# A change to a kernel

A Trainium2 kernel in raw Bass. Each change is traced through the code before it is run; then its result is given, and at the end why.

## The inputs

From the reference program:

~~~python
D_MODEL = 1024
BATCH = 1
SEQ = 1024
DEPTH = 2
DEC_BATCH = 8
DEC_SEQ = 8
PAST_LEN = 256
PAGE_SIZE = 128
N_A_LAYERS = DEPTH // 2
N_B_LAYERS = DEPTH - N_A_LAYERS
D_FF = 4 * D_MODEL
EPS = 1e-6
A_HEADS = 8
A_DK = D_MODEL // A_HEADS
A_DV = D_MODEL // A_HEADS
A_QK_W = A_HEADS * A_DK
A_V_W = A_HEADS * A_DV
A_CONV = 4
A_CHUNK = 64
A_CONV_W = 2 * A_QK_W + A_V_W
A_IN_W = A_CONV_W + A_V_W + 2 * A_HEADS
B_HEADS = 8
B_HD = D_MODEL // (2 * B_HEADS)
B_QK_W = B_HEADS * 2 * B_HD
B_V_W = B_HEADS * 2 * B_HD
ROPE_THETA = 500000.0
ROT_DIM = B_HD // 4
Q_BLOCK = 128
kernel_name = "yoco_gdn_diffattn_step"
~~~

The reference program's inputs, by name, type and shape:

~~~text
x_prompt: float32 [1, 1024, 1024]
x_sample: float32 [8, 8, 1024]
cache_k: float32 [20, 128, 8, 2, 64]
cache_v: float32 [20, 128, 8, 128]
page_table: int32 [8, 2]
state_delta: float32 [1, 8, 8, 128, 128]
state_conv: float32 [1, 8, 3, 3072]
ln_mix: float32 [2, 1024]
ln_mlp: float32 [2, 1024]
w_up: float32 [2, 1024, 4096]
w_down: float32 [2, 4096, 1024]
w_in_a: float32 [1, 1024, 4112]
conv_a: float32 [1, 4, 3072]
a_log: float32 [1, 8]
dt_bias: float32 [1, 8]
o_norm_a: float32 [1, 128]
w_out_a: float32 [1, 1024, 1024]
ln_kv: float32 [1024]
w_kv: float32 [1024, 2048]
k_norm: float32 [64]
w_q_b: float32 [1, 1024, 1024]
q_norm_b: float32 [1, 64]
lam_q1: float32 [1, 64]
lam_k1: float32 [1, 64]
lam_q2: float32 [1, 64]
lam_k2: float32 [1, 64]
subln_b: float32 [1, 128]
w_out_b: float32 [1, 1024, 1024]
~~~

## The kernel

This version passes the check below. Parts that the changes do not touch are left out, as marked.

~~~python
import math
import numpy as np
import concourse.bass as bass
from concourse import mybir
F32 = mybir.dt.float32
F32R = mybir.dt.float32r
BF16 = mybir.dt.bfloat16
I32 = mybir.dt.int32
ALU = mybir.AluOpType
ACT = mybir.ActivationFunctionType
AX = mybir.AxisListType
ds = bass.ds
P = 128
# ... lines 14 to 16 left out
NB, NQ = 8, 8
NS = NB * NQ
T = SEQ + NS
GRP = 364
TP = 3 * GRP
# ... lines 22 to 32 left out
B_HD = 64
ROT = B_HD // 4
# ... lines 35 to 39 left out
NEG = -1e30
def causal_mask():
    j, i = np.arange(P)[:, None], np.arange(P)[None, :]
    prompt = (i >= j).astype(np.float32)
    sample = ((i >= j) & (i // NQ == j // NQ)).astype(np.float32)
    return np.stack([prompt, prompt, prompt, sample], 1)
def level_masks():
    j, i = np.arange(P)[:, None], np.arange(P)[None, :]
    out = []
    for l in range(LV):
        b = 1 << l
        out.append(-((i // (2 * b) == j // (2 * b)) & (i % (2 * b) >= b) & (j % (2 * b) < b)).astype(np.float32))
    return np.stack(out, 1)
def rope_tables():
    pos = np.concatenate([np.arange(SEQ), np.tile(PAST + np.arange(NQ), NB), np.zeros(TP - T)]).astype(np.float32)
    inv = (np.float32(THETA) ** (-np.arange(0, ROT, 2, dtype=np.float32) / np.float32(ROT))).astype(np.float32)
    ang = inv[:, None] * pos[None, :]
    cos, sin = np.ones((P, TP), np.float32), np.zeros((P, TP), np.float32)
    for m in range(2):
        for half in range(2):
            r = slice(m * B_HD + half * ROT // 2, m * B_HD + (half + 1) * ROT // 2)
            cos[r], sin[r] = np.cos(ang), np.sin(ang)
    return np.stack([cos, sin], 1)
def rope_swap():
    r = np.zeros((P, P), np.float32)
    for m in range(2):
        for a in range(ROT // 2):
            one, two = m * B_HD + a, m * B_HD + ROT // 2 + a
# ... lines 68 to 71 left out
    def __init__(self, nc, name, per=1):
        self.sem, self.per = nc.alloc_semaphore(name), per
    def at(self, i, k=None):
        v = i * self.per + (self.per if k is None else k)
        return max(v, 0) if isinstance(v, int) else v
class Slab:
    def __init__(self, n0, per=0, j=0):
# ... lines 79 to 81 left out
        self.half = n0 // 2 + (per // 2) * j
def Next(s):
    n0, per, j = s.args
    return Slab(n0 + 1, per, j)
def program(nc, x_prompt, x_sample, cache_k, cache_v, page_table, state_delta, state_conv,
# ... lines 87 to 92 left out
    class Region:
        def __init__(self, at):
            self.at = at
        def tensor(self, name, shape, dt=F32):
            size = int(np.prod(shape[1:])) * (2 if dt == BF16 else 4)
            t = nc.alloc_sbuf_tensor_at(name, shape, dt, offset=base + self.at)
            self.at += (size + 31) // 32 * 32
            assert self.at <= top, (name, self.at, top)
            return t
    mem = Region(0)
# ... lines 103 to 119 left out
    PS = nc.alloc_psum_tensor("ps", [P, 8, 512], F32)
# ... lines 121 to 131 left out
    def scale_slab(pool, s, g):
        pool.wait_ge(w_dma[s.slot], 16 * s.half + 16)
# ... lines 134 to 146 left out
    def slab_products(s, bank, xh, xl, ks, chunks, cols=None, first=True, last=True):
        for k in ks:
            for t, (w, x) in enumerate(((WH, xh), (WH, xl), (WL, xh))):
# ... lines 150 to 161 left out
    mem = Region(work_at)
# ... lines 163 to 166 left out
    LROW = mem.tensor("lam_row", [1, 2, 2, B_HD])
    LPROD = mem.tensor("lam_prod", [1, 2, B_HD])
# ... lines 169 to 172 left out
    keep = Region(top - 12288)
# ... lines 174 to 204 left out
    def start_sync(sp):
        def const(dst, a, name):
            sp.dma_start(dst, nc.inline_tensor(np.ascontiguousarray(a), name).ap()).then_inc(c_in, 16)
        const(IDENT[:, :], np.eye(P, dtype=np.float32), "c_ident")
        xs = x_sample.rearrange("b q d -> (b q) d")
        for t in range(U):
            if t == 4:
                const(ONES[:, :], np.ones((P, P), np.float32), "c_ones")
                rows = [(0, ln_mix[0]), (8, ln_mix[1]), (16, ln_mlp[0]), (24, ln_mlp[1]), (32, ln_kv)]
                for r, v in rows:
# ... lines 215 to 217 left out
                for m in range(2):
                    c = slice(m * B_HD, (m + 1) * B_HD)
# ... lines 220 to 223 left out
                for n, v in enumerate((lam_q1, lam_k1, lam_q2, lam_k2)):
# ... lines 225 to 227 left out
                const(BM[:, :], np.repeat(np.eye(NB, dtype=np.float32), NQ, 0), "c_batch")
# ... lines 229 to 267 left out
    def start_scalar(act):
        exp_ln_set()
        for t in range(U):
# ... lines 271 to 279 left out
            for half in range(2):
                ins = nc.scalar.activation(XH[:, 4 * half:4 * half + 4, t * P:t * P + w],
                                           PS[:, b + half, :].rearrange("p (k c) -> p k c", k=4)[:, :, 0:w], ACT.Copy)
# ... lines 283 to 294 left out
    def start_vector(dve):
# ... lines 296 to 301 left out
        for t in range(U):
# ... lines 303 to 309 left out
            for half in range(2):
                c = (slice(None), slice(4 * half, 4 * half + 4), slice(t * P, t * P + w))
                ins = nc.vector.tensor_tensor(XL[c], PS[:, b + half, :].rearrange("p (k c) -> p k c", k=4)[:, :, 0:w],
# ... lines 313 to 323 left out
    mem = Region(work_at)
    RP = [mem.tensor(f"conv_in_prompt{i}", [P, TAPS - 1 + SEQ]) for i in range(2)]
    RS = [mem.tensor(f"conv_in_sample{i}", [P, NB, TAPS - 1 + NQ]) for i in range(2)]
# ... lines 327 to 350 left out
    SB8 = Region(a_lt).tensor("state_sample", [P, NB, P])
    SQ = Region(a_at).tensor("squares", [P, TP])
    EC = Region(a_t).tensor("exp_cg", [P, UW])
    WT = Region(a_t).tensor("w_t", [P, U, P])
    DT = Region(a_u).tensor("decay_t", [P, UW])
    KBT = Region(a_y).tensor("k_beta_t", [P, UW])
    UZ = Region(a_y).tensor("u_by_batch", [NS, NB, P])
    RN = Region(a_k).tensor("head_rstd", [P, TP])
    mem = Region(a_lt)
# ... lines 360 to 375 left out
    def gates_sync(sp):
# ... lines 377 to 382 left out
        bo = np.kron(np.eye(P // NQ), np.ones((NQ, NQ))).astype(np.float32)
        sp.dma_start(BO8[:, :], nc.inline_tensor(bo, "c_batch_ones").ap()).then_inc(gp, 16)
        bm = np.zeros((P, NB), np.float32)
        bm[:NS] = np.repeat(np.eye(NB, dtype=np.float32), NQ, 0)
# ... lines 387 to 392 left out
    def gates_tensor(pe):
# ... lines 394 to 396 left out
        for k in range(KC):
            for t, (w, x) in enumerate(((WBH, XH), (WBH, XL), (WBL, XH))):
# ... lines 399 to 534 left out
    def cols(u, n=1):
        return slice(u * P, (u + n) * P)
# ... lines 537 to 540 left out
    def b3(bank, n=3):
# ... lines 542 to 610 left out
    def delta_levels_tensor(pe, h):
        def half(r):
# ... lines 613 to 639 left out
        for r in range(NR):
            half(r)
# ... lines 642 to 672 left out
    def scan_sample_u(pe, h):
# ... lines 674 to 677 left out
        for b in range(NB):
            nc.tensor.matmul(PS[:, 3, b * NQ:(b + 1) * NQ], SB8[:, b, :], WT[:, last, b * NQ:(b + 1) * NQ],
                             start=(b == 0), stop=False, skip_group_check=True)
        mm = nc.tensor.matmul(PS[:, 3, 0:NS], VB[:, last, :], UI[:, last, 0:NS], start=False, stop=True,
                              skip_group_check=True)
        mm.then_inc(d_pu.sem, 1)
    def scan_sample_o(pe, h):
# ... lines 685 to 688 left out
        for b in range(NB):
            nc.tensor.matmul(PS[:, 3, b * NQ:(b + 1) * NQ], SB8[:, b, :],
                             QD[:, last * P + b * NQ:last * P + (b + 1) * NQ],
                             start=(b == 0), stop=False, skip_group_check=True)
        pe.wait_ge(d_uc.sem, d_uc.at(h))
        mm = nc.tensor.matmul(PS[:, 3, 0:NS], U8[:, :], ATT[0:NS, last, 0:NS], start=False, stop=True,
                              skip_group_check=True)
        mm.then_inc(d_po.sem, 1)
    def scan_sample_state(pe, h):
# ... lines 698 to 700 left out
        for half in range(2):
            mm = nc.tensor.matmul(PS[:, 5 - half, :], KD[0:NS, last, :], UZ[:, 4 * half:4 * half + 4, :],
# ... lines 703 to 850 left out
    def delta_main_vector(dve, h):
# ... lines 852 to 861 left out
        for G in range(NG):
            c = slice(G * GW, (G + 1) * GW)
# ... lines 864 to 896 left out
    def state_vector(dve, h, t):
# ... lines 898 to 908 left out
        for half in range(2):
            b = slice(4 * half, 4 * half + 4)
            nc.vector.tensor_tensor(SB8[:, b, :], SB8[:, b, :], PS[:, 5 - half, :].rearrange("p (b c) -> p b c", b=4),
                                    ALU.add).then_inc(d_st.sem, 1)
    def conv_tap(dve, h, g, s, w):
# ... lines 914 to 921 left out
        for out, src in ((QKV[s][:, 0:SEQ], RP[s % 2][:, w:w + SEQ]),
                         (QKV[s][:, SEQ:T].rearrange("p (b q) -> p b q", b=NB), RS[s % 2][:, :, w:w + NQ])):
# ... lines 924 to 928 left out
    def evacuate(dve, g, s):
# ... lines 930 to 946 left out
        nc.vector.tensor_tensor(q[:, :, o:o + NQ], PS[:, 2, r:r + NS].rearrange("p (b q) -> p b q", b=NB),
# ... lines 948 to 952 left out
        nc.vector.tensor_copy(TAIL[:, s, o:o + NB * o].rearrange("p (b w) -> p b w", b=NB),
                              q[:, :, NQ:NQ + o]).then_inc(a_ev.sem, 1)
# ... lines 955 to 1094 left out
    mem = Region(mix_at)
    OL = mem.tensor("mix_lo", [P, H, TP], F32R)
    mem = Region(mix_at)
    HID0 = [mem.tensor(f"hidden0_{n}", [P, 4, TP], F32R) for n in ("hi", "lo")]
    mem = Region(work_at)
# ... lines 1100 to 1104 left out
    YT = Region(work_at).tensor("y_rows", [P, 2, D])
    mem = Region(work_at)
    HID1 = [mem.tensor(f"hidden1_{n}", [P, 4, TP], F32R) for n in ("hi", "lo")]
    HID = [HID0, HID1]
    def flat(ap):
        return ap.rearrange("p a c -> p (a c)")
    def chunk(t, m):
        return t[:, m, :] if isinstance(m, int) else flat(t[:, ds(m, 1), :])
# ... lines 1113 to 1136 left out
        def tensor(self, pe):
            def body(j):
                for s in range(2):
                    n = self.slab(j, s)
                    pe.wait_ge(w_lo.sem, w_lo.at(n.n))
                    pe.wait_ge(self.free.sem, self.free.at(2 * j + s - 2))
                    for k in range(KC):
                        if isinstance(j, int) and s == 0:
                            pe.wait_ge(self.lo.sem, self.lo.at(k))
                        mm = slab_products(n, 3 * s, OH, OL, [k], KC)
                    mm.then_inc(w_used.sem, 1)
            body(0)
            with pe.Fori(1, KC // 2) as j:
                body(j)
# ... lines 1151 to 1202 left out
    class Mlp:
        def __init__(self, name, nb, layer, gain_col, before, next_gain, last):
            self.nb, self.layer, self.gain, self.next_gain, self.last = nb, layer, gain_col, next_gain, last
            self.before = before
            self.half = Steps(nc, name + "_down_half")
# ... lines 1208 to 1219 left out
        def steps(self, part, j):
            if part == "head":
                order, n, o, u, d, per = [("up", 0, 0)], 0, 0, 0, 0, (0, 0, 0, 0)
            elif part == "loop":
# ... lines 1224 to 1236 left out
            after = [x[0] for x in out[1:]] + ["next" if part == "tail" else "up"]
            return [(*x, a) for x, a in zip(out, after)]
        def run(self, eng, body):
            def part(name, j):
                for x in self.steps(name, j):
                    body(name, *x)
            part("head", 0)
            with eng.Fori(0, 3) as j:
                part("loop", j)
            part("tail", 0)
# ... lines 1247 to 1255 left out
        def sync(self, sp):
            def body(part, kind, g, par, s, n, o, op, u, up, d, after):
                if part != "head" or s >= 2:
                    self.load(sp, kind, g, s, n)
            self.run(sp, body)
        def tensor(self, pe):
            def body(part, kind, g, par, s, n, o, op, u, up, d, after):
                first = part == "head" and s == 0
                pe.wait_ge(w_lo.sem, w_lo.at(n.n))
                if kind == "up":
                    pe.wait_ge(self.free.sem, self.free.at(o - 2))
                    for k in range(KC):
                        if first:
                            self.before.x_ready(pe, k)
                        mm = slab_products(n, 3 * op, XH, XL, [k], KC)
                    mm.then_inc(w_used.sem, 1)
                    if first:
                        pe.wait_ge(self.before.sums.sem, self.before.sums.at(KC - 1))
                        for c in range(3):
                            if c == 2:
                                pe.wait_ge(self.rs.sem, self.rs.at(0, 1))
                            nc.tensor.matmul(PS[:, 6 + c % 2, 0:GRP], ONES[:, :], SQA[:, c * GRP:(c + 1) * GRP],
                                             start=True, stop=True).then_inc(self.ss.sem, 1)
                    return
                if s == 0:
                    pe.wait_ge(self.lo.sem, self.lo.at(4 * g + 3))
                for a in range(2):
                    pe.wait_ge(self.free.sem, self.free.at(o + a - 2))
                    mm = slab_products(n, 3 * ((op + a) % 2), HID[par][0], HID[par][1], range(4), 4,
                                       cols=slice(a * P, (a + 1) * P))
                    mm.then_inc(self.half.sem if a == 0 else w_used.sem, 1)
            self.run(pe, body)
        def scalar(self, act):
            def body(part, kind, g, par, s, n, o, op, u, up, d, after):
                if after != "next" or not self.last:
                    hi_slab(act, Next(n))
                if part == "head" and s == 0:
# ... lines 1293 to 1305 left out
                elif part == "tail" and g == 7 and not self.last:
# ... lines 1307 to 1313 left out
        def vector(self, dve):
            def body(part, kind, g, par, s, n, o, op, u, up, d, after):
                if after != "next" or not self.last:
                    lo_slab(dve, Next(n))
                if kind == "up":
                    dve.wait_ge(w_used.sem, w_used.at(n.n))
                    if part == "head" and s == 0:
# ... lines 1321 to 1325 left out
                for a in range(2):
                    m = 2 * s + a
                    if a == 0:
                        dve.wait_ge(self.half.sem, self.half.at(d))
                    else:
                        dve.wait_ge(w_used.sem, w_used.at(n.n))
                    if s == 0 and a == 0:
                        dve.wait_ge(self.free.sem, self.free.at(o, 0))
                    nc.vector.tensor_tensor(grouped(ACC[:, m, :]), banks(3 * ((op + a) % 2)), grouped(ACC[:, m, :]),
                                            ALU.add).then_inc(self.free.sem, 1)
                    if part == "tail" and g == 7 and not self.last:
                        if m == 0:
                            dve.wait_ge(self.rs.sem, self.rs.at(0))
                            nc.vector.memset(SQA[:, :], 0.0).then_inc(self.zero.sem, 1)
                        dve.wait_ge(self.xh.sem, self.xh.at(m))
                        nc.vector.tensor_tensor(XL[:, m, :], ACC[:, m, :], XH[:, m, :].bitcast(F32), ALU.subtract
                                                ).then_inc(self.xl.sem, 1)
            self.run(dve, body)
        def gpsimd(self, pool):
            def body(part, kind, g, par, s, n, o, op, u, up, d, after):
                if after != "next":
                    scale_slab(pool, Next(n), self.gain if after == "up" else None)
                elif not self.last:
                    scale_slab(pool, Next(n), self.next_gain)
                if kind == "up":
                    pool.wait_ge(self.hid.sem, self.hid.at(u))
                    nc.gpsimd.tensor_tensor(HID[par][1][:, s, :], TMP[up][:, :], HID[par][0][:, s, :].bitcast(F32),
                                            ALU.subtract).then_inc(self.lo.sem, 1)
                elif part == "tail" and g == 7 and not self.last:
                    for a in range(2):
                        m = 2 * s + a
                        pool.wait_ge(self.zero.sem, self.zero.at(0))
                        pool.wait_ge(self.sq.sem, self.sq.at(m))
                        pool.wait_ge(self.sums.sem, self.sums.at(m, 0))
                        nc.gpsimd.tensor_tensor(SQA[:, :], SQA[:, :], SQT[:, :], ALU.add).then_inc(self.sums.sem, 1)
            self.run(pool, body)
    N_OUT_A, N_MLP0, N_ATT, N_OUT_B, N_MLP1 = 32, 40, 104, 128, 136
    def delta_done(e):
        e.wait_ge(o_mu.sem, o_mu.at(H - 1))
        e.wait_ge(d_so, 32 * H)
        e.wait_ge(a_to, 32 * H)
    proj_a = Proj("out_a", N_OUT_A, w_out_a[0], delta_done, G_MLP0)
    mlp0 = Mlp("mlp0", N_MLP0, 0, G_MLP0, proj_a, G_KV, False)
    def att_done(e):
        e.wait_ge(b_mi.sem, b_mi.at(H - 1))
        e.wait_ge(b_ko, 32 * H)
        e.wait_ge(b_vo, 32 * H)
    proj_b = Proj("out_b", N_OUT_B, w_out_b[0], att_done, G_MLP1)
    mlp1 = Mlp("mlp1", N_MLP1, 1, G_MLP1, proj_b, None, True)
    mem = Region(work_at)
    COS = mem.tensor("rope_cos", [P, TP])
    SIN = mem.tensor("rope_sin", [P, TP])
    kq_at = mem.at
    KQ = [mem.tensor(f"{n}_roped", [P, TP]) for n in "kq"]
    RB = [mem.tensor(f"kqv_raw{i}", [P, TP]) for i in range(2)]
    sq_at = mem.at
    SQB = mem.tensor("kq_squared", [P, TP])
    RNB = mem.tensor("kq_rstd", [P, TP])
    SWS = Region(sq_at).tensor("swapped_sin", [P, TP])
    VT = mem.tensor("v_token", [P, U, P])
    KTM = mem.tensor("k_token", [P, U, P])
    PB = [mem.tensor(f"probs{i}", [P, 2, SEQ]) for i in range(1)]
    probs1_at = mem.at
    PB.append(mem.tensor("probs1", [P, 2, SEQ]))
    PT = [mem.tensor(f"probs_t{i}", [P, SEQ // P, P]) for i in range(2)]
    CP = mem.tensor("cache_pages", [P, NB * NPG, P])
    QZ = mem.tensor("q_by_batch", [P, NB * P + P])
    QF = mem.tensor("q_all_batches", [P, P])
    SPB = mem.tensor("sample_probs", [P, PAST + NS])
    CM = mem.tensor("combine", [P, NS])
    STK = mem.tensor("stacked_ident", [P, NS])
    PTS = mem.tensor("sample_probs_t", [P, 3, NS])
    OTB = [mem.tensor(f"o_tile{i}", [P, P]) for i in range(2)]
    SQO = [mem.tensor(f"o_tile_squared{i}", [P, P]) for i in range(2)]
    RNO = [mem.tensor(f"o_tile_rstd{i}", [P, P]) for i in range(2)]
# ... lines 1401 to 1412 stand in the diff
    b_sum = Steps(nc, "att_sum", 3)
    b_rs = Steps(nc, "att_rstd", 4)
    b_ct = Steps(nc, "att_constants_made")
    b_ev = Steps(nc, "kqv_out", 3)
    b_sq = Steps(nc, "kq_squares")
    b_pe = Steps(nc, "kq_sums", 3)
    b_ln = Steps(nc, "kq_rstd_steps", 4)
    b_nm = Steps(nc, "kq_normed")
    b_sw = Steps(nc, "kq_swapped", 3)
    b_t1 = Steps(nc, "kq_swapped_sin", 3)
    b_rp = Steps(nc, "kq_rope", 2)
    b_kin = nc.alloc_semaphore("cache_k_in")
    b_vin = nc.alloc_semaphore("cache_v_in")
    b_pt = Steps(nc, "cache_k_transposed", 4)
    b_pc = Steps(nc, "cache_k_copied", 4)
    b_kt = Steps(nc, "k_to_token", 3)
    b_kc = Steps(nc, "k_token_copied", 3)
    b_vt = Steps(nc, "v_to_token", 3)
    b_vc = Steps(nc, "v_token_copied", 3)
    b_ko = nc.alloc_semaphore("k_out")
    b_vo = nc.alloc_semaphore("v_out")
    b_qz = Steps(nc, "q_by_batch_made")
    b_ss = Steps(nc, "sample_scores")
    b_sv = Steps(nc, "sample_softmax", 5)
    b_se = Steps(nc, "sample_exp")
    b_sa = Steps(nc, "sample_combined")
    b_sc = Steps(nc, "sample_combined_copied")
    b_s = Steps(nc, "scores", 2 * NT)
    b_mx = Steps(nc, "score_max", 4 * NT)
    b_ex = Steps(nc, "score_exp", 2 * NT)
    b_av = Steps(nc, "probs_combined", 4 * NT)
    b_tt = Steps(nc, "probs_transposed", NT)
    b_tc = Steps(nc, "probs_t_copied", NT)
    b_pv = Steps(nc, "att_out", NT + 1)
    b_oc = Steps(nc, "att_out_copied", 2 * NT + 2)
# ... lines 1448 to 1454 stand in the diff
    def outputs_of_step(i):
        if i == 0:
            return []
        return [i - 1] if i <= SAMPLE_AT else [SAMPLE_AT, i] if i == SAMPLE_AT + 1 else [i]
    def att_slab(j, a, s):
        return Slab(N_ATT + 6 * j + 3 * a + s) if isinstance(j, int) else Slab(N_ATT + 3 * a + s, 6, j)
    def att_load(sp, j, a, s):
        src = w_q_b[0] if s == 1 else w_kv
        off = a * P + (D if s == 2 else 0)
        load_slab(sp, att_slab(j, a, s), src[:, ds(j * 2 * P + off, P)].rearrange("(k p) c -> p k c", p=P))
    def att_first_loads(sp):
        for s in range(2):
            att_load(sp, 0, 0, s)
    def over_heads(eng, body):
        body(0, 0, False)
        body(0, 1, False)
        with eng.Fori(1, H // 2 - 1) as j:
            body(j, 0, False)
            body(j, 1, False)
        body(H // 2 - 1, 0, False)
        body(H // 2 - 1, 1, True)
    def att_sync(sp):
# ... lines 1477 to 1487 stand in the diff
                             (STK[:, :], np.concatenate([np.eye(NS)] * 2), "c_stack"),
                             (MASKF[:, :], mask, "c_masks")):
            sp.dma_start(dst, nc.inline_tensor(np.ascontiguousarray(a.astype(np.float32)), name).ap()).then_inc(b_in, 16)
        sp.dma_start(PGT[:, :], page_table.rearrange("b n -> (b n)").rearrange("(a n) -> a n", a=1)).then_inc(b_in, 16)
        sp.wait_ge(b_in, 16 * 7)
        def page(n):
            return ds(sp.value_load(PGT[0:1, n:n + 1], min_val=0, max_val=cache_k.shape[0] - 1), 1)
        def body(j, a, last):
            h = 2 * j + a
            att_load(sp, j, a, 2)
            for n in range(NB * NPG):
                number = page(n)
                if n == 0:
                    sp.wait_ge(b_pv.sem, b_pv.at(h - 1, SAMPLE_AT + 1))
                sp.dma_start(CP[:, n, :], cache_k[number, :, ds(h, 1), :, :].rearrange(
                    "a t b m d -> (a t b) (m d)")).then_inc(b_kin, 16)
            if last:
                proj_b.first_loads(sp)
            else:
                for s in range(2):
                    att_load(sp, j + a, 1 - a, s)
            for n in range(NB * NPG):
                number = page(n)
                if n == 0:
                    sp.wait_ge(b_pt.sem, b_pt.at(h))
                elif n == NB * NPG - 1:
                    sp.wait_ge(b_kc.sem, b_kc.at(h))
                sp.dma_start(CP[:, n, :], cache_v[number, :, ds(h, 1), :].rearrange(
                    "a t b d -> (a t b) d")).then_inc(b_vin, 16)
            cols_h = ds(h * P, P)
            sp.dma_start(k_prompt[0].rearrange("t h m d -> t (h m d)")[:, cols_h].rearrange("(u p) c -> p u c", p=P),
                         KTM[:, 0:NT, :]).then_inc(b_ko, 16)
            sp.dma_start(k_sample.rearrange("b q h m d -> (b q) (h m d)")[:, cols_h], KTM[0:NS, NT, :]).then_inc(b_ko, 16)
            sp.wait_ge(b_vc.sem, b_vc.at(h))
            sp.dma_start(v_prompt[0].rearrange("t h d -> t (h d)")[:, cols_h].rearrange("(u p) c -> p u c", p=P),
                         VT[:, 0:NT, :]).then_inc(b_vo, 16)
            sp.dma_start(v_sample.rearrange("b q h d -> (b q) (h d)")[:, cols_h], VT[0:NS, NT, :]).then_inc(b_vo, 16)
        over_heads(sp, body)
    def map_rows(m):
        return slice(m * B_HD, (m + 1) * B_HD)
    def kq_sums(pe, i):
        for c in range(3):
            if c == 0:
                pe.wait_ge(b_sq.sem, b_sq.at(i))
            if c == 2:
                pe.wait_ge(b_ln.sem, b_ln.at(i, 1))
            nc.tensor.matmul(PS[:, 6 + c % 2, 0:GRP], BO64[:, :], SQB[:, c * GRP:(c + 1) * GRP],
                             start=True, stop=True).then_inc(b_pe.sem, 1)
    def kq_swaps(pe, s, i):
        for c in range(3):
            if c == 0:
                pe.wait_ge(b_nm.sem, b_nm.at(i))
            if c == 2:
                pe.wait_ge(b_t1.sem, b_t1.at(i, 1))
            nc.tensor.matmul(PS[:, 6 + c % 2, 0:GRP], SWAP[:, :], RB[s][:, c * GRP:(c + 1) * GRP],
                             start=True, stop=True).then_inc(b_sw.sem, 1)
    def score_bank(i, m):
        return 2 * m + (i % 2 if i < 4 else 0)
    def score_row(i, m):
        b = score_bank(i, m)
# ... lines 1548 to 1569 stand in the diff
            pe.wait_ge(b_tc.sem, b_tc.at(h, i))
        else:
            pe.wait_ge(b_sc.sem, b_sc.at(h))
        for t in range(i + 1):
            mm = nc.tensor.transpose(PS[:, 4 + t // 4, (t % 4) * P:(t % 4 + 1) * P], PB[i % 2][:, 0, t * P:(t + 1) * P],
                                     IDENT[:, :])
        mm.then_inc(b_tt.sem, 1)
    def values(pe, h, p):
        i = out_tile(p)
        if p > 0:
            pe.wait_ge(b_oc.sem, b_oc.at(h, 2 * p))
        if i < NT:
            pe.wait_ge(b_tc.sem, b_tc.at(h, i + 1))
            for t in range(i + 1):
                mm = nc.tensor.matmul(PS[:, 6, 0:P], VT[:, t, :], PT[i % 2][:, t, :], start=(t == 0), stop=(t == i))
        else:
            pe.wait_ge(b_vin, 16 * NB * NPG * (h + 1))
            for n in range(NB * NPG):
                b = n // NPG
                nc.tensor.matmul(PS[:, 6, b * NQ:(b + 1) * NQ], CP[:, n, :], PTS[:, n % NPG, b * NQ:(b + 1) * NQ],
                                 start=(n == 0), stop=False, skip_group_check=True)
            mm = nc.tensor.matmul(PS[:, 6, 0:NS], VT[0:NS, NT, :], PTS[0:NS, 2, :], start=False, stop=True,
                                  skip_group_check=True)
        mm.then_inc(b_pv.sem, 1)
    def out_sum(pe, h, p):
        pe.wait_ge(b_oc.sem, b_oc.at(h, 2 * p + 2))
        if p > 0:
            pe.wait_ge(b_on.sem, b_on.at(h, 2 * p - 1))
        w = tile_width(out_tile(p))
        nc.tensor.matmul(PS[:, 7, 0:w], ONES[:, :], SQO[p % 2][:, 0:w], start=True, stop=True).then_inc(b_os.sem, 1)
    def att_tensor(pe):
        pe.wait_ge(mlp0.free.sem, mlp0.free.at(95))
        def body(j, a, last):
            h = 2 * j + a
            for s in range(3):
                n = att_slab(j, a, s)
                pe.wait_ge(w_lo.sem, w_lo.at(n.n))
                if s == 0:
                    pe.wait_ge(b_ex.sem, b_ex.at(h, 0))
                elif s == 1:
                    pe.wait_ge(b_tc.sem, b_tc.at(h, 0))
                    pe.wait_ge(b_on.sem, b_on.at(h, 0))
                else:
                    pe.wait_ge(b_ev.sem, b_ev.at(h, 1))
                for k in range(KC):
                    if isinstance(h, int) and h == 0 and s == 0:
                        mlp0.x_ready(pe, k)
                    mm = slab_products(n, 3 * (s % 2), XH, XL, [k], KC)
                    if s == 0 and not (isinstance(h, int) and h == 0):
                        if k == 1:
                            values(pe, h - 1, NT)
                            out_sum(pe, h - 1, NT - 1)
                        elif k == 3:
                            out_sum(pe, h - 1, NT)
                    if s > 0 and k == 2:
                        pe.wait_ge(b_ct.sem, b_ct.at(NBC - 1))
                        kq_sums(pe, 2 * h + s - 1)
                    if s > 0 and k == 5:
                        kq_swaps(pe, s - 1, 2 * h + s - 1)
                mm.then_inc(w_used.sem, 1)
                if isinstance(h, int) and h == 0 and s == 0:
                    pe.wait_ge(mlp0.sums.sem, mlp0.sums.at(KC - 1))
                    for c in range(3):
                        if c == 2:
                            pe.wait_ge(b_rs.sem, b_rs.at(0, 1))
                        nc.tensor.matmul(PS[:, 6 + c % 2, 0:GRP], ONES[:, :], SQA[:, c * GRP:(c + 1) * GRP],
                                         start=True, stop=True).then_inc(b_sum.sem, 1)
            pe.wait_ge(b_t1.sem, b_t1.at(2 * h + 1))
            pe.wait_ge(b_kin, 16 * NB * NPG * (h + 1))
# ... lines 1639 to 1644 left out
            for src, done, bank in ((KQ[0], b_kt, 3), (RB[0], b_vt, 0)):
# ... lines 1646 to 1664 left out
            nc.tensor.matmul(PS[:, 4, PAST:PAST + NS], QF[:, :], KQ[0][:, SEQ:T], start=True, stop=False)
            nc.tensor.matmul(PS[:, 4, PAST:PAST + NS], IDB[:, :], MSB[:, :], start=False, stop=True).then_inc(b_ss.sem, 1)
# ... lines 1667 to 1686 left out
    def att_scalar(act):
# ... lines 1688 to 1696 left out
        def body(j, a, last):
            h = 2 * j + a
            for s in range(2):
# ... lines 1700 to 1705 left out
                for c in range(3):
                    act.wait_ge(b_pe.sem, b_pe.at(i, c + 1))
                    nc.scalar.activation(RNB[:, c * GRP:(c + 1) * GRP], PS[:, 6 + c % 2, 0:GRP], ACT.Ln,
                                         scale=1.0 / B_HD, bias=EPS).then_inc(b_ln.sem, 1)
                act.wait_ge(b_ln.sem, b_ln.at(i, 3))
                nc.scalar.activation(RNB[:, :], RNB[:, :], ACT.Exp, scale=-0.5,
                                     bias=0.0 if s == 0 else -0.5 * math.log(B_HD)).then_inc(b_ln.sem, 1)
# ... lines 1713 to 1721 left out
                    act.wait_ge(b_pv.sem, b_pv.at(h, 0))
                for g in range(3):
                    act.wait_ge(ready.sem, ready.at(h, g + 1))
                    if g < 2:
                        nc.scalar.activation(dst[:, 3 * g:3 * g + 3, :], b3(src0 + g), ACT.Copy).then_inc(done.sem, 1)
                    else:
                        nc.scalar.activation(dst[:, 6:8, :], b3(src0 + g, 2), ACT.Copy)
                        nc.scalar.activation(dst[0:NS, 8, :], PS[0:NS, src0 + g, 2 * P:3 * P], ACT.Copy).then_inc(done.sem, 1)
            act.wait_ge(b_sv.sem, b_sv.at(h, 2))
            act.wait_ge(b_sa.sem, b_sa.at(h, 0))
            nc.scalar.activation(SPB[:, :], PS[:, 4, 0:PAST + NS], ACT.Exp, bias=SC[:, NT, 1, 0:1],
                                 accum_out=SC[:, NT, 2, 0:1]).then_inc(b_se.sem, 1)
            def exps(i):
                if i < 2:
                    act.wait_ge(b_tt.sem, b_tt.at(h, 0))
                    if i == 1:
                        act.wait_ge(b_ss.sem, b_ss.at(h))
                else:
                    act.wait_ge(b_tt.sem, b_tt.at(h, i - 1))
                for m in range(2):
                    act.wait_ge(b_mx.sem, b_mx.at(h, 4 * i + 2 * m + 2))
                    nc.scalar.activation(PB[i % 2][:, m, 0:(i + 1) * P], score_row(i, m),
                                         ACT.Exp, bias=SC[:, i, 1, m:m + 1], accum_out=SC[:, i, 2, m:m + 1]
                                         ).then_inc(b_ex.sem, 1)
            def probs_t(i):
                act.wait_ge(b_tt.sem, b_tt.at(h, i + 1))
                if i < 2:
                    act.wait_ge(b_pv.sem, b_pv.at(h, 0))
                else:
                    act.wait_ge(b_pv.sem, b_pv.at(h, i - 1 if i - 2 < SAMPLE_AT else i))
                dst = PT[i % 2][:, 0:i + 1, :].rearrange("p t c -> p (t c)")
                src = PS[:, 4:6, :].rearrange("p b c -> p (b c)")[:, 0:(i + 1) * P]
                nc.scalar.activation(dst, src, ACT.Copy).then_inc(b_tc.sem, 1)
            def out(p):
                w = tile_width(out_tile(p))
                act.wait_ge(b_pv.sem, b_pv.at(h, p + 1))
                act.wait_ge(b_mi.sem, b_mi.at(h, max(p - 1, 0)))
                act.wait_ge(b_os.sem, b_os.at(h, max(p - 1, 0)))
                nc.scalar.activation(OTB[p % 2][:, 0:w], PS[:, 6, 0:w], ACT.Copy).then_inc(b_oc.sem, 1)
                nc.scalar.activation(SQO[p % 2][:, 0:w], PS[:, 6, 0:w], ACT.Square).then_inc(b_oc.sem, 1)
            def out_rstd(p):
                w = tile_width(out_tile(p))
                act.wait_ge(b_os.sem, b_os.at(h, p + 1))
                nc.scalar.activation(RNO[p % 2][:, 0:w], PS[:, 7, 0:w], ACT.Ln, scale=2.0 ** -64 / P,
                                     bias=EPS * 2.0 ** -64).then_inc(b_on.sem, 1)
                act.wait_ge(b_on.sem, b_on.at(h, 2 * p + 1))
                nc.scalar.activation(RNO[p % 2][:, 0:w], RNO[p % 2][:, 0:w], ACT.Exp, scale=-0.5,
                                     bias=math.log(1.0 - LAM_INIT) - 32 * math.log(2.0)).then_inc(b_on.sem, 1)
            exps(0)
            act.wait_ge(b_sa.sem, b_sa.at(h))
            act.wait_ge(b_pv.sem, b_pv.at(h, 0))
            nc.scalar.activation(PTS[:, 0:2, :].rearrange("p n c -> p (n c)"), PS[:, 5, 0:2 * NS], ACT.Copy)
            nc.scalar.activation(PTS[0:NS, 2, :], PS[0:NS, 5, 2 * NS:3 * NS], ACT.Copy).then_inc(b_sc.sem, 1)
            for i in range(NT):
                if i + 1 < NT:
                    exps(i + 1)
                probs_t(i)
                for p in outputs_of_step(i):
                    out(p)
                    if p > 0:
                        out_rstd(p - 1)
            out(NT)
            out_rstd(NT - 1)
            out_rstd(NT)
        over_heads(act, body)
    def att_vector(dve):
        def constants():
            dve.wait_ge(b_in, 16 * 7)
            nc.vector.memset(MIX[:, :, T:TP], 0.0).then_inc(b_ct.sem, 1)
# ... lines 1791 to 1798 stand in the diff
        def body(j, a, last):
            h = 2 * j + a
            lo_slab(dve, Next(att_slab(j, a, 0)))
            for s in range(2):
                i = 2 * h + s
                dve.wait_ge(w_used.sem, w_used.at(att_slab(j, a, s).n))
                if s == 0:
                    dve.wait_ge(b_vt.sem, b_vt.at(h, 0))
                else:
                    dve.wait_ge(b_rp.sem, b_rp.at(i - 2))
                if isinstance(h, int) and h == 0 and s == 0:
                    dve.wait_ge(b_rs.sem, b_rs.at(0))
                nc.vector.tensor_tensor(grouped(RB[s][:, :]), banks(3 * s), grouped(RSTD[:, :]), ALU.mult
                                        ).then_inc(b_ev.sem, 1)
                if isinstance(h, int) and h == 0 and s == 0:
                    constants()
                dve.wait_ge(b_ln.sem, b_ln.at(i))
                dve.wait_ge(b_ev.sem, b_ev.at(h, s + 1))
                col = C_KNORM if s == 0 else C_QNORM
                nc.vector.scalar_tensor_tensor(RB[s][:, :], RB[s][:, :], PAR[:, col:col + 1], RNB[:, :], ALU.mult,
                                               ALU.mult).then_inc(b_nm.sem, 1)
                lo_slab(dve, Next(att_slab(j, a, s + 1)))
                dve.wait_ge(b_rp.sem, b_rp.at(i, 0))
                for c in range(3):
                    dve.wait_ge(b_sw.sem, b_sw.at(i, c + 1))
                    nc.vector.tensor_tensor(SWS[:, c * GRP:(c + 1) * GRP], PS[:, 6 + c % 2, 0:GRP],
                                            SIN[:, c * GRP:(c + 1) * GRP], ALU.mult).then_inc(b_t1.sem, 1)
            dve.wait_ge(w_used.sem, w_used.at(att_slab(j, a, 2).n))
            dve.wait_ge(b_rp.sem, b_rp.at(2 * h, 1))
            nc.vector.tensor_tensor(grouped(RB[0][:, :]), banks(0), grouped(RSTD[:, :]), ALU.mult).then_inc(b_ev.sem, 1)
            dve.wait_ge(b_rp.sem, b_rp.at(2 * h + 1))
            dve.wait_ge(b_ss.sem, b_ss.at(h, 0))
            for m in range(2):
                r = map_rows(m)
                q = KQ[1][r, SEQ:T]
                nc.vector.tensor_copy(QF[r, m * NS:(m + 1) * NS], q)
                ins = nc.vector.tensor_copy(
                    QZ[r, 0:NB * (P + NQ)].rearrange("p (b c) -> p b c", b=NB)[:, :, m * NS:m * NS + NQ],
                    q.rearrange("p (b q) -> p b q", b=NB))
            ins.then_inc(b_qz.sem, 1)
            def maxima(i):
                for m in range(2):
                    dve.wait_ge(b_s.sem, b_s.at(h, 2 * i + m + 1))
                    nc.vector.tensor_reduce(SC[:, i, 0, m:m + 1], score_row(i, m), AX.X, ALU.max).then_inc(b_mx.sem, 1)
                    dve.wait_ge(b_mx.sem, b_mx.at(h, 4 * i + 2 * m + 1))
                    nc.vector.tensor_scalar(SC[:, i, 1, m:m + 1], SC[:, i, 0, m:m + 1], -1.0, None, ALU.mult
                                            ).then_inc(b_mx.sem, 1)
            def combine(i):
                dve.wait_ge(b_ex.sem, b_ex.at(h, 2 * i + 2))
                p = PB[i % 2]
                n = (i + 1) * P
                nc.vector.reciprocal(SC[:, i, 3, :], SC[:, i, 2, :]).then_inc(b_av.sem, 1)
                dve.wait_ge(b_av.sem, b_av.at(h, 4 * i + 1))
                nc.vector.tensor_scalar(SC[:, i, 4, 0:1], SC[:, i, 3, 1:2], LAM[:, 0:1], None, ALU.mult).then_inc(b_av.sem, 1)
                nc.vector.tensor_scalar(p[:, 0, 0:n], p[:, 0, 0:n], SC[:, i, 3, 0:1], None, ALU.mult).then_inc(b_av.sem, 1)
                dve.wait_ge(b_av.sem, b_av.at(h, 4 * i + 3))
                nc.vector.scalar_tensor_tensor(p[:, 0, 0:n], p[:, 1, 0:n], SC[:, i, 4, 0:1], p[:, 0, 0:n], ALU.mult,
                                               ALU.add).then_inc(b_av.sem, 1)
            def mix(p):
                i = out_tile(p)
                w = tile_width(i)
                dve.wait_ge(b_on.sem, b_on.at(h, 2 * p + 2))
                o = MIX[:, ds(h, 1), i * P:i * P + w].rearrange("p a c -> p (a c)") if not isinstance(h, int) else \
                    MIX[:, h, i * P:i * P + w]
                nc.vector.scalar_tensor_tensor(o, OTB[p % 2][:, 0:w], PAR[:, C_SUBLN:C_SUBLN + 1], RNO[p % 2][:, 0:w],
                                               ALU.mult, ALU.mult).then_inc(b_mi.sem, 1)
            dve.wait_ge(b_ss.sem, b_ss.at(h))
            nc.vector.tensor_reduce(SC[:, NT, 0, 0:1], PS[:, 4, 0:PAST + NS], AX.X, ALU.max).then_inc(b_sv.sem, 1)
            dve.wait_ge(b_sv.sem, b_sv.at(h, 1))
            nc.vector.tensor_scalar(SC[:, NT, 1, 0:1], SC[:, NT, 0, 0:1], -1.0, None, ALU.mult).then_inc(b_sv.sem, 1)
# ... lines 1869 to 1886 left out
    def att_gpsimd(pool):
        def body(j, a, last):
# ... lines 1889 to 1891 left out
            for s in range(2):
# ... lines 1893 to 1895 left out
                pool.wait_ge(b_s.sem, b_s.at(h, 0))
                nc.gpsimd.tensor_tensor(KQ[s][:, :], RB[s][:, :], COS[:, :], ALU.mult).then_inc(b_rp.sem, 1)
                pool.wait_ge(b_t1.sem, b_t1.at(i))
                pool.wait_ge(b_rp.sem, b_rp.at(i, 1))
                nc.gpsimd.tensor_tensor(KQ[s][:, :], KQ[s][:, :], SWS[:, :], ALU.add).then_inc(b_rp.sem, 1)
# ... lines 1901 to 1926 left out
    def result_copy(eng, copy, half):
        for t in range(U):
# ... lines 1929 to 1932 left out
            copy(YT[0:w, t % 2, half * 512:(half + 1) * 512], PS[0:w, 4 * (t % 2) + half, :]).then_inc(y_cp[half].sem, 1)
# ... lines 1934 to 1992 left out
_OUTS = [(1, SEQ, D), (NB, NQ, D), (1, SEQ, H, 2, B_HD), (1, SEQ, H, 2 * B_HD), (NB, NQ, H, 2, B_HD),
         (NB, NQ, H, 2 * B_HD), (1, 1, H, DH, DH), (1, NB, H, DH, DH), (1, 1, TAPS - 1, CONVW),
         (1, NB, TAPS - 1, CONVW)]
def kernel(**inputs):
# ... lines 1997 to 2000 left out
    for name in _INS:
        a = np.ascontiguousarray(inputs[name])
        arrays[f"in_{name}"] = a
        args.append(nc.dram_tensor(f"in_{name}", a.shape, mybir.dt.from_np(a.dtype), kind="ExternalInput").ap())
    for i, shape in enumerate(_OUTS):
# ... lines 2006 to 2009 left out
~~~

## The check

Each version is built for the chip and then run in the instruction-level simulator with its race detector on. The run must end, and the outputs must be finite and agree with the reference within bounds. A version can fail by a data race, a semaphore race, a deadlock, NaN or inf, wrong values, a read of memory that it has not written, or a refusal by the build. The simulator fills memory that was never written with NaN and refuses most reads of bytes that still belong to an earlier tile.

## Change 1, to the kernel above

~~~diff
--- before.py
+++ after.py
@@ -1401,12 +1401,13 @@
     BO64 = mem.tensor("map_ones", [P, P])
     SWAP = mem.tensor("rope_swap", [P, P])
     IDB = mem.tensor("ident_bf16", [P, P], BF16)
-    MDB = mem.tensor("diag_mask_bf16", [P, P], BF16)
+    IDH = mem.tensor("ident_halves_bf16", [P, 2, P], BF16)
+    MDH = mem.tensor("diag_mask_halves_bf16", [P, 2, P], BF16)
     MSB = mem.tensor("sample_mask_bf16", [P, NS], BF16)
     SC = mem.tensor("softmax_scalars", [P, U, 5, 2])
     LC = mem.tensor("lam_by_map", [P, 1])
     PGT = mem.tensor("page_numbers", [1, NB * NPG], I32)
-    MASKF = Region(kq_at).tensor("masks_f32", [P, P + NS])
+    MASKF = Region(kq_at).tensor("masks_f32", [P, 4 * P + NS])
     KCT = Region(probs1_at).tensor("cache_keys_t", [P, NB * NPG, P])
     NT = SEQ // P
     b_in = nc.alloc_semaphore("att_constants_in")
@@ -1448,7 +1449,7 @@
     b_os = Steps(nc, "att_out_sum", NT + 1)
     b_on = Steps(nc, "att_out_rstd", 2 * NT + 2)
     b_mi = Steps(nc, "att_mix", NT + 1)
-    NBC = 8
+    NBC = 9
     SAMPLE_AT = 5
     def out_tile(p):
         return p if p < SAMPLE_AT else NT if p == SAMPLE_AT else p - 1
@@ -1477,11 +1478,14 @@
         mlp0.x_ready(sp, KC - 1)
         sp.wait_ge(b_sum.sem, b_sum.at(0))
         tables = rope_tables()
-        mask = np.zeros((P, P + NS), np.float32)
+        mask = np.zeros((P, 4 * P + NS), np.float32)
         q, k = np.arange(P)[:, None], np.arange(P)[None, :]
-        mask[:, :P] = np.where(k > q, NEG, 0.0)
+        for n, full in enumerate((np.eye(P), np.where(k > q, NEG, 0.0))):
+            for part in range(2):
+                rows = full[part * B_HD:(part + 1) * B_HD]
+                mask[:, (2 * n + part) * P:(2 * n + part + 1) * P] = np.concatenate([rows, rows])
         q, k = (np.arange(P) % NS)[:, None], np.arange(NS)[None, :]
-        mask[:, P:] = np.where((q // NQ == k // NQ) & (k % NQ <= q % NQ), 0.0, NEG)
+        mask[:, 4 * P:] = np.where((q // NQ == k // NQ) & (k % NQ <= q % NQ), 0.0, NEG)
         for dst, a, name in ((COS[:, :], tables[:, 0], "c_cos"), (SIN[:, :], tables[:, 1], "c_sin"),
                              (BO64[:, :], np.kron(np.eye(2), np.ones((B_HD, B_HD))), "c_map_ones"),
                              (SWAP[:, :], rope_swap(), "c_swap"),
@@ -1548,22 +1552,28 @@
         return PS[:, b, 0:(i + 1) * P] if i < 4 else \
             PS[:, b:b + 2, :].rearrange("p b c -> p (b c)")[:, 0:(i + 1) * P]
     def scores(pe, h, i):
+        d = slice((i % 4) * P, (i % 4 + 1) * P)
+        queries = [KQ[1][map_rows(m), i * P:(i + 1) * P] for m in range(2)]
         for m in range(2):
-            q = KQ[1][map_rows(m), i * P:(i + 1) * P]
             if 2 <= i < 4:
                 pe.wait_ge(b_ex.sem, b_ex.at(h, 2 * (i - 2) + m + 1))
             elif i >= 4:
                 pe.wait_ge(b_ex.sem, b_ex.at(h, 2 * (i - 1) + m + 1))
-            for c in range(i // 4 + 1):
-                n = min(i * P - 512 * c, 512)
-                if n > 0:
-                    nc.tensor.matmul(PS[:, score_bank(i, m) + c, 0:n], q, KQ[0][map_rows(m), 512 * c:512 * c + n],
-                                     start=True, stop=True)
-            d = slice((i % 4) * P, (i % 4 + 1) * P)
-            nc.tensor.matmul(PS[:, score_bank(i, m) + i // 4, d], q, KQ[0][map_rows(m), i * P:(i + 1) * P],
+        for c in range(i // 4 + 1):
+            n = min(i * P - 512 * c, 512)
+            if n > 0:
+                for m in range(2):
+                    nc.tensor.matmul(PS[:, score_bank(i, m) + c, 0:n], queries[m],
+                                     KQ[0][map_rows(m), 512 * c:512 * c + n], start=True, stop=True)
+        for m in range(2):
+            nc.tensor.matmul(PS[:, score_bank(i, m) + i // 4, d], queries[m], KQ[0][map_rows(m), i * P:(i + 1) * P],
                              start=True, stop=False)
-            nc.tensor.matmul(PS[:, score_bank(i, m) + i // 4, d], IDB[:, :], MDB[:, :], start=False, stop=True
-                             ).then_inc(b_s.sem, 1)
+        for part in range(2):
+            for m in range(2):
+                mm = nc.tensor.matmul(PS[:, score_bank(i, m) + i // 4, d], IDH[map_rows(m), part, :],
+                                      MDH[map_rows(m), part, :], start=False, stop=part == 1)
+                if part == 1:
+                    mm.then_inc(b_s.sem, 1)
     def probs_transpose(pe, h, i):
         pe.wait_ge(b_av.sem, b_av.at(h, 4 * i + 4))
         if i > 0:
@@ -1791,8 +1801,9 @@
             nc.vector.memset(QZ[:, :], 0.0).then_inc(b_ct.sem, 1)
             nc.vector.memset(QF[:, :], 0.0).then_inc(b_ct.sem, 1)
             nc.vector.tensor_copy(IDB[:, :], IDENT[:, :]).then_inc(b_ct.sem, 1)
-            nc.vector.tensor_copy(MDB[:, :], MASKF[:, 0:P]).then_inc(b_ct.sem, 1)
-            nc.vector.tensor_copy(MSB[:, :], MASKF[:, P:P + NS]).then_inc(b_ct.sem, 1)
+            nc.vector.tensor_copy(flat(IDH[:, :, :]), MASKF[:, 0:2 * P]).then_inc(b_ct.sem, 1)
+            nc.vector.tensor_copy(flat(MDH[:, :, :]), MASKF[:, 2 * P:4 * P]).then_inc(b_ct.sem, 1)
+            nc.vector.tensor_copy(MSB[:, :], MASKF[:, 4 * P:4 * P + NS]).then_inc(b_ct.sem, 1)
             nc.vector.tensor_copy(LC[0:NS, :], ONES[0:NS, 0:1]).then_inc(b_ct.sem, 1)
             nc.vector.tensor_copy(LC[NS:P, :], LAM[NS:P, 0:1]).then_inc(b_ct.sem, 1)
             dve.wait_ge(b_ct.sem, b_ct.at(NBC - 1))
~~~

### Trace

1. Hunks in order.
- Allocation: `MDB` [128,128] bf16 gives way to `IDH` and `MDH`, each [128,2,128] bf16; 768 bytes more per partition.
- `MASKF` (alias at `kq_at`) grows from 192 to 576 fp32 columns.
- `NBC` goes from 8 to 9 (semaphore `b_ct`).
- `att_sync`: new host layout of `mask`.
- `scores`: the `b_ex` waits of both maps move to the front; matmuls interleave over `m`; the mask matmul becomes two 64-row matmuls per map; banks 0 to 3, `b_s`.
- `constants`: two copies replace one; the `MSB` source moves to columns 512:576.

2. Space. The growth is 768 bytes and the lines for `top` and `work_at` are left out, so no total can be formed. `MASKF` takes 576·4 = 2304 bytes from `kq_at`; `KQ[0]` starts there and has TP·4 = 1092·4 = 4368 bytes. The alias stays inside `KQ[0]`.

3. Is `MASKF` read before `KQ[0]` is overwritten? `constants()` opens with `dve.wait_ge(b_in, 16 * 7)`; the DMA count is still six constants plus `PGT`, so 112 means all have landed. It ends with `dve.wait_ge(b_ct.sem, b_ct.at(NBC - 1))`, and only then comes the `scalar_tensor_tensor` that increments `b_nm`. The last GpSimd write of `KQ[0]` waits on `b_t1`, which is later still. The waits in front of the first write, `KQ[s] = RB[s] * COS`, are partly left out (1893 to 1895); it reads the normed `RB[s]`, and whatever order it has is per tensor, not per column. Is the wider DMA destination free? The same block of DMAs fills `COS` and `SIN`, which lie in front of it in the same region, behind `mlp0.x_ready` and `b_sum.at(0)`. With `HID1` at `work_at` spanning 2·4·4368 = 34944 bytes, both the old range (8736 to 9504) and the new (8736 to 11040) lie in the first `HID1` tensor, bytes 0 to 17472. No new earlier owner appears among the printed tensors.

4. Count of `b_ct`: memsets of `MIX`, `QZ`, `QF` (3), copies `IDB`, `IDH`, `MDH`, `MSB` (4), two `LC` copies (2): 9. `b_ct.at(8)` = 8·1+1 = 9. TensorE waits for the same 9 at `s > 0 and k == 2`, ahead of `kq_sums` and of any `scores`. So `IDH` and `MDH` are written in full, 256 columns on 128 partitions, before the first read. The neighbouring copies write disjoint tensors and only share `MASKF` as a source.

5. Layout. Column block `2n + part`: block 0 is eye rows 0:64 stacked twice, block 1 eye rows 64:128, block 2 mask rows 0:64, block 3 mask rows 64:128. `flat(IDH)` takes columns 0:256, so `IDH[p, part, c]` = 1 where c = 64·part + p%64. `MDH[p, part, k]` = mask[64·part + p%64, k]. The sample mask sits at 512:576 on both sides.

6. Product. The matmul gives out[c,k] = Σ_p IDH[p,part,c]·MDH[p,part,k] over the 64 partitions of `map_rows(m)`. For part 0 rows c < 64 receive mask[c,k] and rows 64 to 127 receive 0. For part 1 rows 64 to 127 receive mask[c,k]. The sum is the whole mask, as `IDB`·`MDB` gave. Each product is 0, 1·0 or 1·(-1e30): finite. Both operands are bf16 in SBUF and start at the same partition, 0 or 64; the output is [128,128] fp32 inside one bank.

7. Banks and accumulation bits. The Trainium skill, PSUM — Partial Sum Buffer, states that a first matmul clears the written-bits of its whole bank on the quadrants it writes, not the data, so two groups open at once in the same bank and quadrant must not both start.
- i = 0: banks 0 and 2, d = 0:128, n = 0 so no full block. Start on 0, start on 2, then part 0 and part 1 add on each.
- i = 1: banks 1 and 3; columns 0:128 start and stop, then d = 128:256 starts, clearing bits only; the masks add on d.
- i = 4: banks 0,1 for m = 0 and 2,3 for m = 1; c = 0 has n = 512 into banks 0 and 2; c = 1 has n = 0; diagonal in banks 1 and 3, d = 0:128.
- i = 7: c = 1 has n = 384 into banks 1 and 3; diagonal d = 384:512 in the same banks, started afterwards.
The two maps never share a bank, and between the diagonal start and the last mask matmul no other start reaches that bank.

8. Row tiles. The same skill page warns that writes from different row tiles into one bank collide. Interleaving puts row tile 0 (m = 0) next to row tile 64 (m = 1). Within one call their banks are 2m + ..., disjoint by step 7. Across calls of `scores` the banks 0,1 always belong to m = 0 and 2,3 to m = 1. The full-array mask matmul, which shared a bank with a 64-row matmul, is gone; every write to a score bank now comes from one row tile.

9. Waits on `b_ex` (16 per head). Both now stand before any matmul: i = 2 waits 1 then 2, i = 3 waits 3 and 4, i = 4 waits 7 and 8, i = 7 waits 13 and 14. The values are unchanged and only come earlier, so reuse of a bank still follows the exp that read it. For i = 4 the value 8 covers exps of i = 2 and 3 on banks 0 to 3. No wait was dropped.

10. Can the earlier wait deadlock? `scores(i)` now needs exp(i-1, m = 1) before its first matmul. That exp needs `b_mx` from `maxima(i-1)`, which needs `b_s` of `scores(i-1)`, and `b_tt.at(h, i-2)`. The m = 0 exp of the same call needs that same `b_tt` value, which was awaited at this point of the TensorE stream already. In `maxima` the m = 1 reduce follows m = 0 directly, and in `exps` no wait on `scores(i)` stands between the two exps. No cycle forms. The call order of `scores` lies in lines 1667 to 1686, left out.

11. Increments of `b_s`. Two per call: part 1, m = 0, then part 1, m = 1. Values 2i+1 and 2i+2 as `maxima` expects (`2 * i + m + 1`); 16 per head. The Trainium skill, TensorE: Matmul & The Clock Gate, states that matmuls start and end in program order, so value 2i+1 covers every write to the m = 0 banks. While VectorE reads them, TensorE still writes the last m = 1 matmul, in bank 2 or 3: another bank. All reads of `KQ` precede both increments, so `pool.wait_ge(b_s.sem, b_s.at(h, 0))` keeps its meaning.

12. Weighing. Counts, layout, banks and waits all agree; no fault is found on any schedule. The riskiest new access is the pair of 64-row mask matmuls accumulating while the other map's group is open; `score_bank` with `2 * m` closes it, and `b_ct.at(NBC - 1)` = 9 covers the operands. The remaining doubt is the 768 bytes against an unseen `top`. The version is expected to pass.

Verdict before the run: it passes the check (chance of passing: 88 in 100).

### Result

The version passed the check. It also gave the right result on a Trainium2 chip.

## Why change 1 passed

A near version failed with a data race:

~~~text
PsumBankConflict: PSUM bank conflict (core 0): PE WRITE(ps) and the earlier PE WRITE(ps) both use PSUM bank 0, partitions 0-31, and nothing orders them: the earlier instruction is PE instruction #10265 and engine PE is only synchronized with PE instructions through #10252. PSUM collision: two Tensor Engine matmuls from different row tiles (stationary operands at SBUF partitions 0 and 64, tiling mode 64x128) write the same PSUM bank quadrant (partitions 0-127 and 0-127) without ordering. The PE array runs different row tiles of one tiling mode concurrently; on trn2 this is NRT error 1004 (PSUM_COLLISION) at 4 or more fp32 columns per matmul and silently wrong sums at 1-2 columns.
[cut]
~~~

From that version to this one (the hunks that bear on the fault; 3 others are left out):

~~~diff
--- before.py
+++ after.py
@@ -1565,10 +1569,9 @@
             nc.tensor.matmul(PS[:, score_bank(i, m) + i // 4, d], queries[m], KQ[0][map_rows(m), i * P:(i + 1) * P],
                              start=True, stop=False)
-        for half in range(2):
+        for part in range(2):
             for m in range(2):
-                r = map_rows((m + half) % 2)
-                mm = nc.tensor.matmul(PS[:, score_bank(i, m) + i // 4, d], IDB[r, :], MDB[r, :],
-                                      start=False, stop=half == 1)
-                if half == 1:
+                mm = nc.tensor.matmul(PS[:, score_bank(i, m) + i // 4, d], IDH[map_rows(m), part, :],
+                                      MDH[map_rows(m), part, :], start=False, stop=part == 1)
+                if part == 1:
                     mm.then_inc(b_s.sem, 1)
     def probs_transpose(pe, h, i):
@@ -1799,6 +1802,7 @@
             nc.vector.memset(QF[:, :], 0.0).then_inc(b_ct.sem, 1)
             nc.vector.tensor_copy(IDB[:, :], IDENT[:, :]).then_inc(b_ct.sem, 1)
-            nc.vector.tensor_copy(MDB[:, :], MASKF[:, 0:P]).then_inc(b_ct.sem, 1)
-            nc.vector.tensor_copy(MSB[:, :], MASKF[:, P:P + NS]).then_inc(b_ct.sem, 1)
+            nc.vector.tensor_copy(flat(IDH[:, :, :]), MASKF[:, 0:2 * P]).then_inc(b_ct.sem, 1)
+            nc.vector.tensor_copy(flat(MDH[:, :, :]), MASKF[:, 2 * P:4 * P]).then_inc(b_ct.sem, 1)
+            nc.vector.tensor_copy(MSB[:, :], MASKF[:, 4 * P:4 * P + NS]).then_inc(b_ct.sem, 1)
             nc.vector.tensor_copy(LC[0:NS, :], ONES[0:NS, 0:1]).then_inc(b_ct.sem, 1)
             nc.vector.tensor_copy(LC[NS:P, :], LAM[NS:P, 0:1]).then_inc(b_ct.sem, 1)
~~~

The weak place is the mask added to the diagonal score block by 64-row matmuls. The Trainium skill, PSUM — Partial Sum Buffer, states that different row tiles may not access one PSUM bank at the same time and that software must order them; the message says the PE array runs them concurrently.

The near version chose `r = map_rows((m + half) % 2)` for `IDB[r, :], MDB[r, :]`. For m = 0, half 0 reads partitions 0:64 and half 1 reads 64:128, and both write `score_bank(i, 0) + i // 4`, bank 0 at i = 0, with no wait between. That matches "stationary operands at SBUF partitions 0 and 64" on bank 0. The later write is likely the half 1, m = 0 matmul; the message names no lines.

This version reads `IDH[map_rows(m), part, :]` and `MDH[map_rows(m), part, :]`. `np.concatenate([rows, rows])` puts each 64-row half on both partition ranges, so `part` picks the half while the row tile stays that of `queries[m]`. `score_bank` gives banks 0 and 1 to m = 0, banks 2 and 3 to m = 1: inside `scores`, one row tile per bank. Both parts together add the whole mask. `NBC = 9` matches the nine `b_ct` increments, so `IDH` and `MDH` are written before TensorE reads them.

The trace in hindsight. Step 8 decided it: each score bank is written by one row tile within `scores`, the rule that the near version broke. Steps 6 and 7 support it. Step 3 has false offsets: `Region.tensor` rounds each size up to a multiple of 32 bytes, so `COS` and `SIN` take 4384 bytes each and `kq_at` lies 8768 bytes past `work_at`, not 8736. The old range is 8768 to 9536 and the new one 8768 to 11072; both still lie in the first `HID1` tensor, so the conclusion stands. The last sentence of step 8 is too wide: banks 0 to 3 are also written outside `scores`, for example by `slab_products` in `att_tensor`. Step 10 names exp(i-1, m = 1), which holds for i >= 4 only; for i = 2 and 3 the wait is on exp(i-2), and for i < 2 `scores` has no such wait. The result settles the doubt of steps 2 and 12: the 768 added bytes fit. Step 3 rested on the left-out waits ahead of the first GpSimd write of `KQ[0]`, and step 10 on the left-out call order of `scores`; the run showed no race or deadlock at either place.

To carry over. When a 128-row matmul is split into 64-row matmuls, list the start partition of the stationary operand for every matmul into each PSUM bank, and check that, among matmuls of one tiling mode, one bank quadrant sees one row tile unless a wait or an explicit drain stands between the writes.
